# A change to a kernel

A Trainium2 kernel in Tile. Each change is traced through the code before it is run; then its result is given, and at the end why.

## The inputs

From the reference program:

~~~python
D_MODEL = 1024
BATCH = 1
SEQ = 2048
DEPTH = 1
D_MIX = D_MODEL
GLA_WIDTH = D_MIX // 2
GLA_HEADS = 4
GLA_DK = GLA_WIDTH // 2 // GLA_HEADS
GLA_DV = GLA_WIDTH // GLA_HEADS
GLA_RANK = 16
GLA_TAU = 16.0
GLA_CHUNK = 64
DSA_WIDTH = D_MIX - GLA_WIDTH
DSA_HEADS = 8
DSA_DH = DSA_WIDTH // DSA_HEADS
DSA_PATTERN = ((128, 1), (512, 4), (2048, 16))
DSA_BLOCK = 128
REL_BUCKETS = 32
REL_MAX_DIST = 2048
D_FF = 4 * D_MODEL
EPS = 1e-6
NEG = -1e30
IN_SPLITS = (
    GLA_HEADS * GLA_DK,
    GLA_HEADS * GLA_DK,
    GLA_WIDTH,
    GLA_WIDTH,
    GLA_RANK,
    DSA_WIDTH,
    DSA_WIDTH,
    DSA_WIDTH,
)
D_IN = sum(IN_SPLITS)
kernel_name = "hymba_gla_dilated_swa_block"
_drawn_inputs = setup_inputs
def setup_inputs(seed: int = 0) -> dict:
    key = jax.random.key(seed)
    ks = jax.random.split(key, 16)
    f32 = jnp.float32
    nrm = lambda k, shape, scale: jax.random.normal(k, shape, f32) * scale
    return {
        "x": jax.random.normal(ks[0], (BATCH, SEQ, D_MODEL), f32),
        "attn_norm_g": 1.0 + nrm(ks[1], (DEPTH, D_MODEL), 0.02),
        "w_in": nrm(ks[2], (DEPTH, D_MODEL, D_IN), D_MODEL ** -0.5),
        "gla_gate_w2": nrm(ks[3], (DEPTH, GLA_RANK, GLA_HEADS * GLA_DK), GLA_RANK ** -0.5),
        "gla_gate_b": nrm(ks[4], (DEPTH, GLA_HEADS * GLA_DK), 0.1),
        "gla_norm_g": 1.0 + nrm(ks[5], (DEPTH, GLA_WIDTH), 0.02),
        "rel_bias": nrm(ks[6], (REL_BUCKETS, DSA_HEADS), 0.1),
        "w_out": nrm(ks[7], (DEPTH, D_MIX, D_MODEL), D_MIX ** -0.5),
        "mlp_norm_g": 1.0 + nrm(ks[8], (DEPTH, D_MODEL), 0.02),
        "w_ff1": nrm(ks[9], (DEPTH, D_MODEL, D_FF), D_MODEL ** -0.5),
        "w_ff2": nrm(ks[10], (DEPTH, D_FF, D_MODEL), D_FF ** -0.5),
        "final_norm_g": 1.0 + nrm(ks[11], (D_MODEL,), 0.02),
    }
def setup_inputs(seed=0):
    import zlib
    import numpy as np
    out = dict(_drawn_inputs(seed))
    spreads = {}
    factors = {'attn_norm_g': 2.97,
     'gla_gate_b': 3.05,
     'gla_norm_g': 6.558,
     'rel_bias': 6.869,
     'mlp_norm_g': 10.689,
     'final_norm_g': 7.989}
    for name, (base, spread) in spreads.items():
        noise = np.random.default_rng([zlib.crc32(name.encode()), seed]).standard_normal(out[name].shape)
        drawn = base * np.exp(spread * noise) if base else spread * noise
        out[name] = __import__('jax').numpy.asarray(drawn.astype(out[name].dtype))
    for name, factor in factors.items():
        out[name] = (out[name] * factor).astype(out[name].dtype)
    return out
~~~

## The kernel

This version passes the check below. Parts that the changes do not touch are left out, as marked.

~~~python
import math
from contextlib import ExitStack
import numpy as np
import concourse.bass as bass
import concourse.tile as tile
from concourse import mybir
from concourse.masks import make_identity
F32 = mybir.dt.float32
FR = mybir.dt.float32r
I32 = mybir.dt.int32
AF = mybir.ActivationFunctionType
OP = mybir.AluOpType
AX = mybir.AxisListType
S = 2048
D = 1024
NT = S // 128
HT = NT // 2
CH = D // 128
FF = 4096
EPS = 1e-6
BIG = 3e38
NEG = 1e30
GQ, GK, GV, GR, DQ, DK, DV = 0, 256, 512, 1024, 1552, 2064, 2576
DIL = (1, 4, 16)
SLOT = 2112
W1AT = 12
AHEAD, LAG = 3, 2
OTHER = [7, 9, 10, 11, 12, 13] + [14 * k + n for k in (1, 2, 3) for n in (0, 6, 10, 11, 12, 13)]
G0, GE = 8, 56
RELOAD = (10, 11, 12)
BANKS = {"a": 2, "c": 3, "d": 2, "o": 1}
def emit(tc, a, stop=99):
    nc = tc.nc
    V, A, G, T, SP = nc.vector, nc.scalar, nc.gpsimd, nc.tensor, nc.sync
    es = ExitStack()
    const = es.enter_context(tc.tile_pool(name="const", bufs=1))
    up = es.enter_context(tc.tile_pool(name="up", bufs=1))
    psum = es.enter_context(tc.tile_pool(name="psum", bufs=1, space=bass.MemoryType.PSUM))
    dram = es.enter_context(tc.tile_pool(name="dram", bufs=1, space=bass.MemoryType.DRAM))
    def ps(tag):
        return psum.tile([128, 512], F32, name="ps_" + tag, tag=tag, bufs=BANKS[tag])
    def slot(name, dt=F32, n=SLOT):
        return up.tile([128, SLOT], dt, name=name, tag="u", bufs=25)[:, :n]
    def view(t, shape):
        n = int(np.prod(shape))
        names = "abcd"[:len(shape)]
        return t[:, :n].rearrange(f"p ({' '.join(names)}) -> p {' '.join(names)}", **dict(zip(names, shape)))
    def bcast_row(ap, n):
        return bass.AP(tensor=ap.tensor, offset=ap.offset, ap=[[0, 128], [1, n]])
    def mm3(out, sh, sl, mh, ml, first, last):
        T.matmul(out, sh, mh, start=first, stop=False)
        T.matmul(out, sl, mh, start=False, stop=False)
        T.matmul(out, sh, ml, start=False, stop=last)
    def token_rows(ap, c, row, width=D):
        return bass.AP(tensor=ap.tensor, offset=ap.offset + c * 128 * row,
                       ap=[[row, 16], [16 * row, 8], [1, width]])
    A.preload_act_table_set("natural_log_exp_and_others")
    ident = const.tile([128, 128], F32, name="ident")
    make_identity(nc, ident)
    perm = const.tile([128, 128], F32, name="perm")
# ... lines 61 to 63 left out
    pair = const.tile([128, 2], F32, name="pair")
# ... lines 65 to 67 left out
    stats = const.tile([128, 48], F32, name="stats")
    stat_at = [0]
    def stat(n=1):
        if stat_at[0] + n > 48:
            stat_at[0] = 0
        s = stats[:, stat_at[0]:stat_at[0] + n]
        stat_at[0] += n
        return s
    def rstd_of(ssq, width, n=1, bias=eps):
        r = stat(n)
        A.activation(r, ssq, AF.Ln, bias=bias, scale=1.0 / width)
        A.activation(r, r, AF.Exp, scale=-0.5)
        return r
    def normed(src, dst, g):
        ss = stat()
        A.activation(dst, src, AF.Square, accum_out=ss)
        r = rstd_of(ss, D)
        V.scalar_tensor_tensor(dst, src, r, g, op0=OP.mult, op1=OP.mult)
    def split_transposed(src, dst, tags="cd"):
        for q in range(2):
            pv = view(ps(tags[q]), (4, 128))
            for k in range(4):
                T.transpose(pv[:, k, :], src[:, (4 * q + k) * 128:(4 * q + k + 1) * 128], ident)
            oh, ol = dst(q)
            A.activation(oh, pv, AF.Copy)
            V.tensor_tensor(ol, pv, oh.bitcast(F32), op=OP.subtract)
    def T_slots(name, n):
        return [[[view(slot(f"{name}{b}{q}{i}", FR), (4, 512)) for i in range(2)] for q in range(2)] for b in range(n)]
    def T_of(m, t):
        return lambda q: [m[t // 4][q][i][:, :, t % 4 * 128:t % 4 * 128 + 128] for i in range(2)]
    def T_at(m, c, b, cols=slice(0, 512)):
        return [m[b][c // 4][i][:, c % 4, cols] for i in range(2)]
    def log_sigmoid(e, p):
        A.activation(e, p, AF.Abs)
        A.activation(e, e, AF.Exp, scale=-1.0)
        A.activation(e, e, AF.Ln, bias=1.0)
        V.scalar_tensor_tensor(e, p, 0.0, e, op0=OP.min, op1=OP.subtract)
    gqD = dram.tile([2, 128, S], F32, name="gqD")
    gkD = dram.tile([2, 128, S], F32, name="gkD")
    gvD = dram.tile([S, 512], F32, name="gvD")
    srD = dram.tile([S, 512], F32, name="srD")
    glD = dram.tile([S, 256], F32, name="glD")
    qD = [dram.tile([128, 2, S], F32, name=f"qD{p}") for p in range(4)]
    kD = [dram.tile([128, 2, S], F32, name=f"kD{p}") for p in range(4)]
    vD = dram.tile([S, 512], F32, name="vD")
    vN = dram.tile([S, 512], F32, name="vN")
    boD = [[dram.tile([S, 132], F32, name=f"boD{p}_{b}") for b in range(2)] for p in range(4)]
    mixD = dram.tile([S, D], F32, name="mixD")
    hD = dram.tile([S, D], F32, name="hD")
    hTD = dram.tile([2, 7, 128, 4, 512], F32, name="hTD")
    actD = dram.tile([7, 2, FF // 256, 128, 512], F32, name="actD")
    tD = dram.tile([2, FF // 256, 128, 512], F32, name="tD")
    rowD = dram.tile([8, 3, 384], F32, name="rowD")
    rbD = [dram.tile([8, 128, 384], F32, name=f"rbD{d}") for d in range(3)]
    x2 = a["x"].rearrange("o s d -> (o s) d")
    misc = slot("misc")
    gB, gnB, w2b = misc[:, :D], misc[:, D:D + 512], misc[:17, D + 512:D + 768]
    gTs = [misc[:17, D + 768 + 128 * i:D + 896 + 128 * i] for i in range(2)]
    GP = 1056
    xp, bp, acc = slot("xp"), slot("bp"), [slot("acc") for _ in range(3)]
    CX, c11, c12, c21, c22, last = [t[:, GP * q:GP * q + GP] for t in acc for q in range(2)]
    stg_ring = view(last, (4, 264))
    stg_at = [0]
    def stage():
        stg_at[0] = (stg_at[0] + 1) % 4
        return stg_ring[:, stg_at[0]]
    groups = [("dv", DV, 256), ("gr", GR, 264), ("dq", DQ, 128), ("dk", DK, 128), ("dq", DQ + 256, 128),
              ("dk", DK + 256, 128), ("gq", GQ, 128), ("gk", GK, 128), ("gv", GV, 256)]
    NG = len(groups)
    scales = {"dq": -0.125, "gq": 0.125}
    order = (1, 2, 5, 6, 3, 4, 7)
    jobs = [(g, j) for g in range(2 * NG) for j in order]
    w_in = a["w_in"].rearrange("o (c p) n -> p (o c) n", p=128)
    raws = [view(slot("wraw"), (2, 4, 264)) for _ in range(2)]
    combs = [slot("wcomb", FR) for _ in range(3)]
    TF = {j: [slot(f"tb{j}", FR) for _ in range(2 if j < 7 else 1)] for j in order}
    xt = slot("xt")
    TB = {j: [view(t, (4, 512)) for t in TF[j]] for j in order}
    xs = [t[:, D * q:D * q + D] for t in (xp, bp) for q in range(2)] + [c21[:, :D], last[:, :D]]
    xs += [xt[:, D * q:D * q + D] for q in range(2)]
    nTD = dram.tile([7, 128, 4, 512], F32, name="nTD")
    def load_w(g, n, k):
        if g < 2 * NG:
            _, c0, w = groups[g % NG]
            SP.dma_start(raws[n][:, k, :, :w], w_in[:, 4 * k:4 * k + 4, c0 + n * w:c0 + n * w + w])
    def comb(at, w):
        t = view(combs[at % 3], (2, 4, max(w, 256)))
        return [t[:, q, :, :w] for q in range(2)]
    def prep(at):
        if at >= len(jobs):
            return
        g, j = jobs[at]
        kind, _, w = groups[g % NG]
        (a11, a12), (a21, a22) = [[raws[n][:, k, :, :w] for k in range(2)] for n in range(2)]
        hi, lo = comb(at, w)
        src = {1: a11, 2: a12, 5: a21, 6: a21, 3: a12, 4: a22, 7: a21}[j]
        sc = scales.get(kind, 1.0)
        A.activation(hi, src, AF.Copy, scale=sc)
        if sc == 1.0:
            V.tensor_tensor(lo, src, hi.bitcast(F32), op=OP.subtract)
        else:
            V.scalar_tensor_tensor(lo, src, sc, hi.bitcast(F32), op0=OP.mult, op1=OP.subtract)
        if j == 2 and g:
            V.tensor_tensor(a21, a21, a22, op=OP.add)
        if j == 5:
            V.tensor_tensor(a21, a21, a11, op=OP.subtract)
            load_w(g + 1, 0, 0)
            V.tensor_tensor(a12, a12, a21, op=OP.subtract)
        if j == 6:
            V.tensor_tensor(a21, a22, a21, op=OP.subtract)
        if j == 3:
            load_w(g + 1, 0, 1)
        if j == 4:
            load_w(g + 1, 1, 1)
        if j == 7:
            load_w(g + 1, 1, 0)
    def gate(glow, t):
        gT = gTs[t % 2]
        V.memset(gT, 1.0)
        pt = ps("d")
        T.transpose(pt[:16, :128], glow, ident)
        V.tensor_copy(gT[:16], pt[:16, :128])
        pg = ps("d")[:, :256]
        T.matmul(pg, gT, w2b, start=True, stop=True)
        e = stage()[:, :256]
        log_sigmoid(e, pg)
        SP.dma_start(glD[t * 128:t * 128 + 128], e)
    def outputs(g):
        return (c11, (c12, c22)[g % 2], c21, (c22, c12)[g % 2])
    def finish(g, n, k, i):
        kind, c0, w = groups[g % NG]
        tb = 2 * (g // NG) + k
        c = outputs(g)[2 * n + k]
        if w == 128:
            tk = slice(512 * tb, 512 * tb + 512)
            if kind in ("gq", "gk"):
                SP.dma_start((gqD if kind == "gq" else gkD)[n, :, tk], c[:, :512])
                return
            pr = (c0 - (DQ if kind == "dq" else DK)) // 128 + n
            hi = c[:, 512:1024].bitcast(FR)
            A.activation(hi, c[:, :512], AF.Copy)
            V.tensor_tensor(c[:, :512], c[:, :512], hi.bitcast(F32), op=OP.subtract)
            SP.dma_start((qD if kind == "dq" else kD)[pr][:, :, tk], view(c, (2, 512)))
            return
        t = 4 * tb + i
        tk = slice(t * 128, t * 128 + 128)
        s = c[:, i * w:i * w + w]
        if kind == "gr":
            j = n * w
            m = min(w, 512 - j)
            sg = stage()[:, :m]
            log_sigmoid(sg, s[:, :m])
            A.activation(sg, sg, AF.Exp)
            V.tensor_tensor(s[:, :m], sg, s[:, :m], op=OP.mult)
            G.tensor_tensor(s[:, :m], s[:, :m], gnB[:, j:j + m], op=OP.mult)
            SP.dma_start(srD[tk, j:j + m], s[:, :m])
            if m < w:
                gate(s[:, m:w], t)
            return
        j = n * w
        if kind == "dv":
            SP.dma_start(token_rows(vN[:, j:], t, 512, w), s)
        if i == 3:
            SP.dma_start((vD if kind == "dv" else gvD)[512 * tb:512 * tb + 512, j:j + w].rearrange("(i p) n -> p i n", i=4),
                         c[:, :4 * w].rearrange("p (i n) -> p i n", i=4))
    banks, held = [0], {}
    def product(at, i):
        g, j = jobs[at]
        kind, _, w = groups[g % NG]
        two = w == 256
        e = i % 2 if two else 0
        if e == 0:
            held[j, i] = ps("acao"[banks[0] % 4])
            banks[0] += 1
        p = held[j, i - e]
        B, W = TB[j], comb(at, w)
        n = w
        if w == 128:
            n = 512
            for c in range(4):
                mm3(p, W[0][:, c], W[1][:, c], B[0][:, c], B[1][:, c], c == 0, c == 3)
        else:
            q = p[:, e * w:e * w + w]
            tk = slice(i * 128, i * 128 + 128)
            for c in range(4):
                mm3(q, B[0][:, c, tk], B[1][:, c, tk], W[0][:, c], W[1][:, c], c == 0, c == 3)
        def rest():
            if two and e == 0:
                return
            m = n * (1 + e)
            X, c11, c12, c21, c22 = [v[:, (i - e) * n:(i - e) * n + m] for v in (CX, *outputs(g))]
            q = p[:, :m]
            if kind == "dq":
                q, ix, i11, i12, i21, i22 = [v.rearrange(f"p (c {o}) -> p c r i", c=4, i=8) for v, o in
                                             ((q, "r i"), *((v, "i r") for v in (X, c11, c12, c21, c22)))]
            else:
                ix, i11, i12, i21, i22 = X, c11, c12, c21, c22
            def done(*which):
                for t in range(i - e, i + 1):
                    for n, k in which:
                        finish(g, n, k, t)
            if j == 1:
                A.activation(ix, q, AF.Copy)
            elif j == 2:
                V.tensor_tensor(i11, q, ix, op=OP.add)
                done((0, 0))
            elif j == 5:
                A.activation(i22, q, AF.Copy)
            elif j == 6:
                V.tensor_tensor(ix, q, ix, op=OP.add)
                V.tensor_tensor(c12, X, c22, op=OP.add)
            elif j == 3:
                V.tensor_tensor(i12, q, i12, op=OP.add)
                done((0, 1))
            elif j == 4:
                A.activation(i21, q, AF.Copy)
            else:
                V.tensor_tensor(ix, q, ix, op=OP.add)
                V.tensor_tensor(c21, c21, X, op=OP.add)
                V.tensor_tensor(c22, c22, X, op=OP.add)
                done((1, 1), (1, 0))
        return rest
    def bias_rows():
        rb, oh, rbo = xp[:33, :8], view(xp[:33, 8:], (3, 384)), view(bp[:8], (3, 384))
        SP.dma_start(rb[:32], a["rel_bias"])
        V.memset(rb[32:33], NEG)
        V.tensor_scalar(rb[:32], rb[:32], -1.0, None, op0=OP.mult)
        SP.dma_start(oh, a["c_onehot"])
        for d in range(3):
            p = ps("o")
            T.matmul(p[:8, :384], rb, oh[:, d], start=True, stop=True)
            V.tensor_copy(rbo[:, d], p[:8, :384])
        SP.dma_start(rowD, rbo)
    def spread_bias(d, h):
        row = rowD[h:, d]
        tc.keep_in_program_order(
            SP.dma_start(rbD[d][h:h + 2].rearrange("h p n -> p h n"),
                         bass.AP(tensor=row.tensor, offset=row.offset, ap=[[0, 128], [3 * 384, 2], [1, 384]])))
    def split(hi, lo, src):
        A.activation(hi, src, AF.Copy)
        V.tensor_tensor(lo, src, hi.bitcast(F32), op=OP.subtract)
    def x_load(t, dst):
        SP.dma_start(dst, x2[t * 128:t * 128 + 128])
    X = {}
    def x_stat(t):
        ss = stat()
        A.activation(TF[4][0][:, :D], xs[t], AF.Square, accum_out=ss)
        r, X[t] = stat(), stat()
        V.tensor_scalar(r, ss, 1.0 / D, EPS, op0=OP.mult, op1=OP.add)
        G.tensor_tensor(X[t], r, mhalf, op=OP.pow)
    def x_scale(t):
        for cs in (slice(0, 512), slice(512, D)) if t == 0 else (slice(0, D),):
            V.scalar_tensor_tensor(xs[t][:, cs], xs[t][:, cs], X[t], gB[:, cs], op0=OP.mult, op1=OP.mult)
    def transposed(xt, last=None, pin=False, by=ident):
        out = []
        for q in range(2):
            pv = view(ps("cd"[q]), (4, 128))
            for k in range(4):
                of = xt[:, (4 * q + k) * 128:(4 * q + k + 1) * 128]
                ins = T.transpose(pv[:, k, :], last if last is not None and 4 * q + k == 7 else of, by)
                if pin and q + k == 0:
                    tc.keep_in_program_order(ins)
            out.append(pv)
        return out
    def parts(j, i):
        return [v[:, :, i * 128:i * 128 + 128] for v in TB[j]]
    def kept(t, pv):
        for q in range(2):
            A.activation(view(xs[t][:, 512 * q:], (4, 128)), pv[q], AF.Copy)
    def first_half(t, pv):
        i = t % 4
        b11, b21 = [view(xs[i][:, 512 * q:], (4, 128)) for q in range(2)]
        if t < 4:
            split(*parts(1, i), pv[0])
            split(*parts(2, i), pv[1])
            return
        t1, t2 = [view(xs[t][:, 512 * q:], (4, 128)) for q in range(2)]
        V.tensor_tensor(t1, pv[0], b11, op=OP.subtract)
        V.tensor_tensor(t2, pv[1], t1, op=OP.subtract)
        split(*parts(5, i), t1)
        split(*parts(6, i), t2)
        split(*parts(3, i), pv[1])
    def sixth_sum(i):
        b21, t2 = [view(xs[k][:, 512:], (4, 128)) for k in (i, i + 4)]
        V.tensor_tensor(b21, b21, t2, op=OP.subtract)
        split(*parts(4, i), b21)
    def last_sums(i):
        b11, t2 = view(xs[i], (4, 128)), view(xs[i + 4][:, 512:], (4, 128))
        V.tensor_tensor(b11, t2, b11, op=OP.subtract)
        if i == 3:
            TF[7].append(left[0])
            TB[7].append(view(TF[7][1], (4, 512)))
    def second_half():
        b = [view(bp[:, 512 * q:], (4, 128)) for q in range(4)]
        for i in range(4):
            for k in range(2):
                x_load(8 + 4 * k + i, xp[:, D * k:D * k + D])
            yield
            for k in range(2):
                xt = xp[:, D * k:D * k + D]
                ss = stat()
                tc.keep_in_program_order(A.activation(bp[:, :D], xt, AF.Square, accum_out=ss))
                r = rstd_of(ss, D)
                V.scalar_tensor_tensor(xt, xt, r, gB, op0=OP.mult, op1=OP.mult)
            yield
            for k in range(2):
                for q, pv in enumerate(transposed(xp[:, D * k:], pin=True, by=perm)):
                    A.activation(b[2 * k + q], pv, AF.Copy)
                yield
            (b11, b21, b12, b22), (t2, t4, t3) = b, [view(xp[:, 512 * q:], (4, 128)) for q in range(3)]
            V.tensor_tensor(b12, b12, b11, op=OP.subtract)
            V.tensor_tensor(t2, b22, b12, op=OP.subtract)
            for j, v in ((2, b21), (1, b11), (5, b12), (6, t2), (3, b22), (4, t4), (7, t3)):
                if j == 5:
                    yield
                    V.tensor_tensor(t4, b21, t2, op=OP.subtract)
                    V.tensor_tensor(t3, t2, b11, op=OP.subtract)
                SP.dma_start(nTD[j - 1][:, :, i * 128:i * 128 + 128], v)
            yield
    pairs, outs = {}, {}
    def pin(ins, h):
        if h == 0:
            tc.keep_in_program_order(ins)
    def load_head(h):
        pr, hh = divmod(h, 2)
        t = pairs[h] = [slot("qs", FR, S)]
        pin(SP.dma_start(t[0].bitcast(F32), qD[pr][64 * hh:64 * hh + 64].rearrange("r d s -> (r d) s")), h)
        yield
        for part in range(2):
            t.append(slot(f"k{part + 1}", FR, S))
            rows = kD[pr][64 * hh:64 * hh + 64, part]
            pin(SP.dma_start(t[-1].bitcast(F32), bass.AP(tensor=rows.tensor, offset=rows.offset,
                                                         ap=[[2 * S, 64], [0, 2], [1, S]])), h)
            yield
    def reload(n):
        j, cs = order[n // 2], slice(1024 * (n % 2), 1024 * (n % 2) + 1024)
        t = (xp, bp)[n // 2 % 2][:, cs]
        SP.dma_start(t, nTD[j - 1].rearrange("p c s -> p (c s)")[:, cs])
        def rest():
            hi, lo = [v[:, cs] for v in TF[j]]
            tc.keep_in_program_order(A.activation(hi, t, AF.Copy))
            V.tensor_tensor(lo, t, hi.bitcast(F32), op=OP.subtract)
            if n + 4 < 14:
                back.append(reload(n + 4))
        return rest
    with tc.manual_schedule(engines={nc.tensor.engine, nc.vector.engine, nc.scalar.engine, nc.gpsimd.engine}):
        x_load(0, xs[0])
        g1, one = c11[:1, :D], CX[:1, :128]
        A.dma_start(g1, a["attn_norm_g"])
        V.memset(one, 1.0)
        load_w(0, 0, 0)
        x_load(1, xs[1])
        load_w(0, 0, 1)
        x_load(2, xs[2])
        x_load(3, xs[3])
        load_w(0, 1, 0)
        load_w(0, 1, 1)
        for t in range(4, 8):
            x_load(t, xs[t])
        SP.dma_start(gnB, bcast_row(a["gla_norm_g"], 512))
        SP.dma_start(w2b[:16], a["gla_gate_w2"].rearrange("o r k -> (o r) k"))
        SP.dma_start(w2b[16:17], a["gla_gate_b"])
        x_stat(0)
        for q in range(2):
            p = ps("a")
            T.matmul(p, one, g1[:, 512 * q:512 * q + 512], start=True, stop=True)
            V.tensor_copy(gB[:, 512 * q:512 * q + 512], p)
        x_scale(0)
        prep(0)
        def turned(t):
            return transposed(xs[t], by=perm)
        x_stat(1)
        pv0 = turned(0)
        split(*parts(1, 0), pv0[0])
        x_scale(1)
        split(*parts(2, 0), pv0[1])
        rest = product(0, 0)
        prep(1)
        x_stat(2)
        rest()
        pv1 = turned(1)
        kept(0, pv0)
        x_scale(2)
        first_half(1, pv1)
        rest = product(1, 0)
        x_stat(3)
        pv2 = turned(2)
        rest()
        kept(1, pv1)
        a21, a22 = [raws[1][:, k, :, :256] for k in range(2)]
        V.tensor_tensor(a21, a21, a22, op=OP.add)
        x_scale(3)
        x_stat(4)
        first_half(2, pv2)
        rests = [product(at, 1) for at in (0, 1)]
        pv3 = turned(3)
        for rest in rests:
            rest()
        kept(2, pv2)
        x_scale(4)
        x_stat(5)
        first_half(3, pv3)
        rests = [product(at, 2) for at in (0, 1)]
        pv4 = turned(4)
        for rest in rests:
            rest()
        kept(3, pv3)
        x_scale(5)
        prep(2)
        x_stat(6)
        first_half(4, pv4)
        for at in (0, 1):
            product(at, 3)()
        pv = turned(5)
        prep(3)
        prep(4)
        x_stat(7)
        x_scale(6)
        product(2, 0)()
        product(3, 0)()
        first_half(5, pv)
        pv = turned(6)
        product(4, 0)()
        x_scale(7)
        product(2, 1)()
        first_half(6, pv)
        product(3, 1)()
        pv = turned(7)
        product(4, 1)()
        first_half(7, pv)
        for at in (2, 3, 4):
            product(at, 2)()
        left = combs[2:]
        rest = product(2, 3)
        combs[2] = slot("wcomb", FR)
        prep(5)
        sixth_sum(0)
        rest()
        sixth_sum(1)
        rests = [product(at, 3) for at in (3, 4)]
        prep(6)
        for rest in rests:
            rest()
        sixth_sum(2)
        sixth_sum(3)
        for i in range(4):
            last_sums(i)
        for i in range(4):
            split(*parts(7, i), view(xs[i], (4, 128)))
    other, back = second_half(), []
    for at in range(5, len(jobs)):
        g = jobs[at][0]
        if at + 2 > 6:
            prep(at + 2)
        if at in (7 * NG - 7, 7 * NG - 6):
            back.extend(reload(2 * (at - 7 * NG + 7) + k) for k in range(2))
        for i in range(4 if groups[g % NG][2] > 128 else 1):
            product(at, i)()
        if back and at >= 7 * NG - 5:
            back.pop(0)()
            back.pop(0)()
        if at in OTHER:
            next(other)
        if at == len(jobs) - 14:
            heads = load_head(0)
        if at in (len(jobs) - 13, len(jobs) - 10, len(jobs) - 9):
            next(heads)
        if at == 7 * NG + 3:
            bias_rows()
        if 7 * NG + 8 <= at < 7 * NG + 44 and at % 3 == 0:
            spread_bias(2 - (at - 7 * NG - 8) // 12, (at - 7 * NG - 8) // 3 % 4 * 2)
    if stop <= 1:
        es.close()
        return
    def load_v(pr, br, later=lambda n, f, *args: f(*args)):
        vt = view(slot("v"), (NT, 130))
        G.memset(vt[:, :, 0:130:129], 1.0)
        v = vt[:, :, 1:129]
        src = vD[:, pr * 128:pr * 128 + 128]
        if br == 0:
            SP.dma_start(v, src.rearrange("(t p) n -> p t n", p=128))
        elif br == 1:
            w = src.rearrange("(b x r i) n -> b x i r n", b=4, r=4, i=8)
            for b in range(4):
                later(b, lambda b: [SP.dma_start(v[:, 4 * b + r], w[b, :, :, r]) for r in range(4)], b)
        else:
            SP.dma_start(v, vN[:, pr * 128:pr * 128 + 128].rearrange("(p r) n -> p r n", r=16))
        return vt
    nb = [None, None, None]
    def load_bias(d):
        n = 256 if d < 2 else 128
        t = slot(f"nb{d}")
        nb[d] = view(t, (8, n))
        if d == 2:
            nb.append(view(t[:, 1024:], (4, 256)))
        for h in range(8):
            base = rbD[d][h]
            dst = nb[2][:, h] if d == 2 else nb[3][:, h % 4]
            SP.dma_start(dst, bass.AP(tensor=base.tensor, offset=base.offset + 127 + (256 - n),
                                      ap=[[383, 128], [1, n]]))
            if d == 0:
                G.tensor_copy(nb[0][:, h].rearrange("p (w r i) -> p w r i", w=2, r=16),
                              dst.rearrange("p (w i r) -> p w r i", w=2, r=16))
            elif d == 1:
                G.tensor_copy(nb[1][:, h].rearrange("p (w j i) -> p w j i", w=8, j=4),
                              dst.rearrange("p (w i j) -> p w j i", w=8, j=4))
    packed = {}
    def pack_q(h, br, part):
        if part == 0:
            packed[h, br] = slot("qp", FR, S)
        src, dst = pairs[h][0], packed[h, br]
        if br == 1:
            dst = dst[:, 512 * part:512 * part + 512].rearrange("e (r i) -> e i r", r=4)
            src = src[:, 512 * part:512 * part + 512].rearrange("e (i r) -> e i r", r=4)
        else:
            dst = dst.rearrange("e (r i) -> e r i", r=16)[:, 4 * part:4 * part + 4]
            src = src.rearrange("e (i r) -> e r i", r=16)[:, 4 * part:4 * part + 4]
        G.tensor_copy(dst, src)
    def windows(br, n):
        step = (1, 4, 1)[br]
        if br == 2:
            return (n, [0]) if n < 15 else (n - 1, [1])
        return (n, [0]) if n < step else (n - step, [0, 1])
    def k_cols(t, br, first):
        if br == 0:
            return t[:, 128 * first:128 * first + 256]
        if br == 1:
            b, r = divmod(first, 4)
            return t.rearrange("p (x r i) -> p r x i", r=4, i=8)[:, r, 16 * b:16 * b + 32, :]
        return t.rearrange("p (x r i) -> p r x i", r=16, i=8)[:, first:first + 2]
    turn = [0]
    ring = {}
    def work(name):
        i = ring.get(name, 0)
        ring[name] = (i + 1) % 4
        return ring[name + "s"][:, i]
    class Unit:
        def __init__(self, b, ns):
            self.b, self.ns = b, ns
            self.blocks = []
        def scores(self):
# ... lines 609 to 611 left out
            O = self.b.O
            pe = work("pe")
            each = 2 if br < 2 else 1
            for at in range(0, len(self.ns), 2):
                sp = ps("c")
                rest = []
                for e, n in enumerate(self.ns[at:at + 2]):
                    first, used = windows(br, n)
                    q, s = qs[:, 128 * n:128 * n + 128], sp[:, 256 * e:256 * e + 256]
                    T.matmul(s, q, k_cols(k1, br, first), start=True, stop=False)
                    yield
                    T.matmul(s, q, k_cols(k2, br, first), start=False, stop=True)
                    w = 128 * len(used)
                    s = s[:, 128 * used[0]:128 * used[0] + w]
                    p = pe[:, 128 * each * (at + e):128 * each * (at + e) + w]
                    rest.append((n, s, p, w, used, first))
                    if e == 0:
                        yield
                for n, s, p, w, used, first in rest:
                    bias = nb[br][:, h, :] if w == 256 or br == 2 else nb[br][:, h, 128:]
                    nm = O[:, n, 130 + h % 2:131 + h % 2]
                    V.tensor_tensor_reduce(p, s, bias, scale=1.0, scalar=BIG, op0=OP.add, op1=OP.min, accum_out=nm)
                    A.activation(p, p, AF.Exp, bias=nm, scale=-1.0)
                    for i, u in enumerate(used):
                        self.blocks.append((p[:, 128 * i:128 * i + 128], n,
                                            first + ((1, 4, 1)[br] if br < 2 else 1) * u, u == used[0], u == used[-1]))
                yield
        def transpose(self):
            pb = ps("d")
            for i, (src, _, _, _, _) in enumerate(self.blocks):
                T.transpose(pb[:, i * 128:i * 128 + 128], src, ident)
                if i < len(self.blocks) - 1:
                    yield
            w = 128 * len(self.blocks)
            self.pt = work("pt")
            turn[0] ^= 1
# ... lines 648 to 652 left out
        def values(self):
            hh = self.b.h % 2
            cols = slice(hh * 65, hh * 65 + 65)
            for i, (_, n, blk, first, last) in enumerate(self.blocks):
                if n % 4 == 0 and first:
                    self.b.opsum = view(ps("a"), (4, 65))
                T.matmul(self.b.opsum[:, n % 4], self.pt[:, i * 128:i * 128 + 128], self.b.v[:, blk, cols],
                         start=first, stop=last)
                if n % 4 == 3 and last:
                    V.tensor_copy(self.b.O[:, n - 3:n + 1, cols], self.b.opsum)
                yield
    class Branch:
        pass
    def store_branch(pr, br, O, half=1):
        dst = boD[pr][br - 1]
        if br == 1:
            bs = slice(2 * half, 2 * half + 2)
            issue_later(2 - half, dst.rearrange("(b p r) n -> p b (r n)", b=4, r=4)[:, bs],
                        O.rearrange("p (b r) n -> p b (r n)", b=4)[:, bs])
        else:
            issue_later(3, dst.rearrange("(p r) n -> p (r n)", r=16), O.rearrange("p r n -> p (r n)"))
    small = const.tile([128, 96], F32, name="small")
    def combine_load(pr, half):
        ts, u = slice(8 * half, 8 * half + 8), slot("cmb")
        R = [view(u[:, 1056 * b:], (8, 132)) for b in range(2)]
        for b in range(2):
            SP.dma_start(R[b], boD[pr][b].rearrange("(t p) n -> p t n", p=128)[:, ts])
        return R
    def combine(pr, t0, n, loaded, X):
        ts = slice(t0, t0 + n)
        R = [outs[pr, 0][:, ts], *[r[:, t0 % 8:t0 % 8 + n] for r in loaded]]
        at = (small if t0 < 8 else gst["small"])[:, t0 // 4 % 2 * 48 if n == 4 else 0:]
        E, Z, M = view(at, (3, n, 2)), view(at[:, 6 * n:], (2, n, 2)), view(at[:, 10 * n:], (n, 2))
        nm = [r[:, :, 130:132] for r in R]
        den = [r[:, :, 0:130:129] for r in R]
        W = X if pr == 3 else G
        tc.keep_in_program_order(V.tensor_tensor(M, nm[0], nm[1], op=OP.min))
        V.tensor_tensor(M, M, nm[2], op=OP.min)
# ... lines 691 to 718 left out
    def issue_later(n, *args):
        due.append((clock[0] + n, args))
    def issue(now):
        clock[0] = now
        for x in [x for x in due if x[0] <= now]:
            due.remove(x)
            SP.dma_start(*x[1])
# ... lines 726 to 753 left out
    def gla_load(t):
        if t < NT:
            tk = slice(t * 128, t * 128 + 128)
            SP.dma_start(gst["g"][t % 2], glD[tk])
            SP.dma_start(gst["gq"][t % 2], gqD.rearrange("j p s -> p j s")[:, :, tk])
            SP.dma_start(gst["gk"][t % 2], gkD.rearrange("j p s -> p j s")[:, :, tk])
    def gla_load_v(t):
        if t < NT:
            tk = slice(t * 128, t * 128 + 128)
            SP.dma_start(gst["gv"][t % 2], gvD[tk])
            SP.dma_start(gst["sr"][t % 2], srD[tk])
    def gla_decay(t):
        g, ep, em = gst["g"][t % 2], gst["ep"][t % 2], gst["em"][t % 2]
        pb = view(ps("o"), (2, 256))
        for j in range(2):
            T.matmul(pb[:, j, :130], g[:, j * 128:j * 128 + 128], gst["rT"], start=True, stop=True)
        A.activation(ep, pb[:, :, :130], AF.Exp)
        A.activation(em, pb[:, :, :128], AF.Exp, scale=-1.0)
# ... lines 772 to 777 left out
    def gla_scores(t):
        em, pa = gst["em"][t % 2], view(ps("o"), (4, 128))
        for j in range(2):
            T.matmul(pa[:, 2 * j:2 * j + 2], em[:, j], gst["eq"][t % 2][:, j], start=True, stop=True)
        V.copy_predicated(gst["AT"], gst["cm"][:, None, :].to_broadcast([128, 4, 128]), pa)
    def gla_steps():
# ... lines 784 to 787 left out
        for t in range(NT):
# ... lines 789 to 795 left out
            for j in range(2):
                for s in range(2):
                    h, oh = 2 * j + s, po[:, j, s * 128:s * 128 + 128]
                    T.matmul(oh, eq[:, j, s], st[:, j], start=True, stop=False)
                    T.matmul(oh, at[:, h], gv[:, h * 128:h * 128 + 128], start=False, stop=True)
            A.activation(o.rearrange("p (j s) e -> p j (s e)", s=2), po, AF.Copy)
            for h in range(4):
# ... lines 803 to 820 left out
            if more:
                pi, w = view(ps("o"), (2, 256)), gst["w"][1 - t % 2]
                for j in range(2):
                    T.matmul(pi[:, j], kn[:, j], gv[:, j * 256:j * 256 + 256], start=True, stop=True)
                for s in range(2):
                    r = slice(64 * s, 64 * s + 64)
# ... lines 827 to 831 left out
    WO = []
    def load_wo(n):
        for c in range(len(WO), len(WO) + n):
            raw = slot("woraw")[:, :D]
            w = view(slot("wo", FR), (2, D))
            SP.dma_start(raw, wo[:, c])
            A.activation(w[:, 0], raw, AF.Copy)
            V.tensor_tensor(w[:, 1], raw, w[:, 0].bitcast(F32), op=OP.subtract)
            WO.append(w)
    list(heads)
    for part in range(4):
# ... lines 843 to 850 left out
    def alternate(*streams):
        streams = list(streams)
        while streams:
            for x in list(streams):
                if next(x, streams) is streams:
                    streams.remove(x)
    def before(b):
        pr, hh = divmod(b.h, 2)
        if (pr, b.br) not in outs:
            outs[pr, b.br] = view(slot(f"O{b.br}"), (NT, 132))
        b.head, b.O = pairs[b.h], outs[pr, b.br]
    def after(b):
        pr, hh = divmod(b.h, 2)
        if hh and b.br:
            store_branch(pr, b.br, b.O)
        if hh and pr < 3:
            vs[pr + 1, b.br] = load_v(pr + 1, b.br, lambda n, *f: at_unit(clock[0] + AHEAD + 1 + 2 * n, *f))
    units = []
    plan = {}
    def at_unit(n, *f):
        plan.setdefault(n, []).append(f)
    got, running = {}, {}
    def combine_at(pr, t0, n, at, steps):
        if at is not None:
            at_unit(at + AHEAD, lambda: got.update({(pr, t0 // 8): combine_load(pr, t0 // 8)}))
        def step():
            if (pr, t0) not in running:
                running[pr, t0] = combine(pr, t0, n, got[pr, t0 // 8], V if pr == 3 and t0 % 8 else G)
            next(running[pr, t0], None)
        for k in steps:
            at_unit(k + AHEAD, step)
    for pr in range(4):
# ... lines 883 to 885 left out
        for hh, br in seq:
            b = Branch()
            b.h, b.br = 2 * pr + hh, br
            m = 4 if br == 2 else 2
            first = len(units)
            if br:
                for part in range(4) if first else ():
                    at_unit(first - 4 + part, pack_q, b.h, br, part)
            if br == 2 and first:
                pieces = load_head(b.h)
                for n in (13, 11, 8):
# ... lines 897 to 900 left out
            if (pr, br) != (3, 0):
                for n in range(0, NT, m):
                    units.append(Unit(b, range(n, n + m)))
            elif hh:
                for n in range(0, NT, 4):
# ... lines 906 to 910 left out
    NU = len(units)
# ... lines 912 to 914 left out
    for k in range(-AHEAD, NU + LAG):
# ... lines 916 to 930 left out
        alternate(pv, sc, tr)
        if k >= G0 and (k - G0) * GE // 100 > (k - G0 - 1) * GE // 100:
            next(gla, None)
        if 0 <= k - LAG:
            u = units[k - LAG]
            if u.ns[-1] == NT - 1:
                after(u.b)
            elif u.ns[-1] == HT - 1 and u.b.h % 2 and u.b.br == 1:
                store_branch(u.b.h // 2, 1, u.b.O, 0)
    for _ in gla:
# ... lines 941 to 950 left out
    bb, tb = slot("bb"), slot("tb")
    rb, TF, TB = [slot("rb")], {}, {}
    def norm_to_T(src, dst, t):
        normed(src, dst, gM)
# ... lines 955 to 959 left out
        if k == 0:
            return
        (b11, b21, b12, b22), (t2, t4, t3) = b, [view(tb[:, 512 * q:], (4, 128)) for q in range(3)]
        V.tensor_tensor(b12, b12, b11, op=OP.subtract)
        V.tensor_tensor(t2, b22, b12, op=OP.subtract)
        V.tensor_tensor(t4, b21, t2, op=OP.subtract)
        V.tensor_tensor(t3, t2, b11, op=OP.subtract)
        for j, v in ((1, b11), (2, b21), (5, b12), (6, t2), (3, b22), (4, t4), (7, t3)):
            SP.dma_start(hTD[half, j - 1][:, :, i * 128:i * 128 + 128], v)
    turns = [0]
    def reload(j, half, t=None):
        if t is None:
            t = rb[turns[0] % len(rb)]
            turns[0] += 1
        SP.dma_start(t[:, :2048], hTD[half, j - 1].rearrange("p c s -> p (c s)"))
        def rest():
            if j not in TF:
                TF[j] = [slot(f"hb{j}", FR) for _ in range(2)]
                TB[j] = [view(v, (4, 512)) for v in TF[j]]
            for cs in (slice(0, 1024), slice(1024, 2048)):
                split(*[v[:, cs] for v in TF[j]], t[:, cs])
                yield
        return rest()
    def mix_T(t):
        u = view(slot("mx"), (2, D))
        to = D - 128 if t < 8 else D
        for cs in (slice(0, 512), slice(512, to)) if t in (0, 4) else (slice(0, to),):
            SP.dma_start(u[:, 0, cs], mixD[t * 128:t * 128 + 128, cs])
        if t not in tiles[:2]:
            SP.dma_start(u[:, 1], x2[t * 128:t * 128 + 128])
        m = view(slot("mT", FR), (2, CH, 128))
        for q, pv in enumerate(transposed(u[:, 0], outs[3, 0][:, t, 1:129] if t < 8 else None)):
            split(*[m[:, i, 4 * q:4 * q + 4] for i in range(2)], pv)
        return u, m
    w1 = a["w_ff1"].rearrange("o (c p) n -> p (o c) n", p=128)
    NP = FF // 256
    jobs1 = [(g, j) for g in range(2 * NP) for j in order]
    raw1, combs1, acc1 = [], [], []
    def load_w1(g):
        if g < 2 * NP:
            if len(raw1) < 2:
                raw1.append(view(slot("w1raw"), (CH, 256)))
            g0 = g % NP * 256
            SP.dma_start(raw1[g % 2], w1[:, :, g0:g0 + 256])
    def prep1(at):
        if at >= len(jobs1):
            return
        g, j = jobs1[at]
# ... lines 1008 to 1010 left out
        r = raw1[g % 2]
        (a11, a12), (a21, a22) = [[r[:, 4 * k:4 * k + 4, n * 128:n * 128 + 128] for k in range(2)] for n in range(2)]
        c = combs1[at % 4]
        split(c[:, 0], c[:, 1], {1: a11, 2: a12, 5: a21, 6: a21, 3: a12, 4: a22, 7: a21}[j])
        if j == 2:
            V.tensor_tensor(a21, a21, a22, op=OP.add)
        if j == 5:
            V.tensor_tensor(a21, a21, a11, op=OP.subtract)
            V.tensor_tensor(a12, a12, a21, op=OP.subtract)
        if j == 6:
            V.tensor_tensor(a21, a22, a21, op=OP.subtract)
        if j == 7:
            load_w1(g + 2)
    tags = list("acdcadco")
    def bank():
        tags.append(tags.pop(0))
        return ps(tags[-1])
    def product1(at):
# ... lines 1029 to 1035 left out
        B, W = TB[j], combs1[at % 4]
        for c in range(4):
            mm3(p, W[:, 0, c], W[:, 1, c], B[0][:, c], B[1][:, c], c == 0, c == 3)
        def square(v):
            A.activation(v, v, AF.Relu)
            A.activation(v, v, AF.Square)
        def store(q, n, v):
            q.dma_start(actD[n - 1, half, gh], v)
# ... lines 1044 to 1069 left out
    tiles = [8 * half + i + 4 * k for half in range(2) for i in range(4) for k in range(2)]
# ... lines 1071 to 1073 left out
    for at, t in enumerate(tiles):
# ... lines 1075 to 1096 left out
        if at in RELOAD:
            back.append(reload(order[at - RELOAD[0]], 0))
        if at == W1AT:
            load_w1(0)
# ... lines 1101 to 1107 left out
    phases = [(j, half) for j in order2 for half in range(2)]
    raw_a, comb_a, raw_b, comb_b, sums = [], [], [], [], {}
    def load_a(n):
        if n < 4 * len(phases):
            j, half = phases[n // 4]
            if len(raw_a) < 2:
                raw_a.append(view(slot("ra"), (4, 512)))
            SP.dma_start(raw_a[n % 2], actD[j - 1, half, 4 * (n % 4):4 * (n % 4) + 4].rearrange("c p s -> p c s"))
    def prep_a(n):
        if n >= 8 * len(phases):
            return
        if len(comb_a) < 3:
            comb_a.append(view(slot("ca", FR), (2, 2, 512)))
        c = comb_a[n % 3]
        split(c[:, 0], c[:, 1], raw_a[n // 2 % 2][:, n % 2 * 2:n % 2 * 2 + 2])
        if n % 2:
            load_a(n // 2 + 2)
    def load_b(n):
        if n >= 56:
            return
        j, c = order2[n // 8], 2 * (n % 8)
        if len(raw_b) < 2:
            raw_b.append(view(slot("rb2"), (2, 2, 512)))
        pairs2 = tD.rearrange("k c p s -> k p c s")
        of = {(k, m): w2[:, 2 * c + k:2 * c + k + 3:2, 512 * m:512 * m + 512] for k in range(2) for m in range(2)}
        kept = [pairs2[k][:, c:c + 2] for k in range(2)]
        for at, v in enumerate({1: [of[0, 0]], 2: [of[1, 0]], 5: [of[0, 1], of[0, 0]], 6: [of[1, 1], kept[0]],
                                3: [of[1, 1]], 4: [of[1, 0], kept[1]], 7: [of[1, 1], of[0, 1]]}[j]):
            SP.dma_start(raw_b[n % 2][:, at], v)
    def prep_b(n):
        if n >= 56:
            return
        j, c = order2[n // 8], 2 * (n % 8)
        if len(comb_b) < 8:
            comb_b.append(view(slot("cb", FR), (2, 2, 512)))
        v, r = comb_b[n % 8], raw_b[n % 2]
        if j in (5, 6, 4, 7):
            V.tensor_tensor(r[:, 0], r[:, 0], r[:, 1], op=OP.subtract)
        if j in (5, 6):
            SP.dma_start(tD.rearrange("k c p s -> k p c s")[j - 5][:, c:c + 2], r[:, 0])
        split(v[:, 0], v[:, 1], r[:, 0])
        load_b(n + 2)
    def load_h(v, half, t, n):
        rows = hD[1024 * half + 512 * t:1024 * half + 512 * t + 512, 512 * n:512 * n + 512]
        SP.dma_start(v, rows.rearrange("(i p) n -> p i n", p=128))
    def output(C, half, t, i, last=False):
        scr = sums["scr"][:, 512 * (i % 4):512 * (i % 4) + 512]
        ss, part = stat(2), stat()
        for n in range(2):
# ... lines 1157 to 1166 left out
    def taken(ph, i, p):
        j, half = phases[ph]
        R = sums.setdefault(half, {})
        if j == 1 and i == 0:
            R["X"] = view(slot("sumX"), (4, 512))
            for name, t, n in (("a", 0, 0), ("b", 0, 1), ("d", 1, 1)):
                R[name] = view(slot("sum" + name), (4, 512))
                load_h(R[name], half, t, n)
        if "scr" not in sums:
            sums["scr"] = slot("scr")
        X, ca, cb, cd = [R[k][:, i] for k in "Xabd"]
        def add(x, y):
            V.tensor_tensor(x, x, y, op=OP.add)
# ... lines 1180 to 1199 left out
        else:
            add(ca, p)
            add(cd, p)
            output([ca, cd], half, 1, i, ph == len(phases) - 1 and i == 3)
    def mm2(p, n, c, i):
        l, r = comb_a[n % 3], comb_b[n % 8]
        tk = slice(i * 128, i * 128 + 128)
        mm3(p, l[:, 0, c, tk], l[:, 1, c, tk], r[:, 0, c], r[:, 1, c], n % 8 == 0 and c == 0, n % 8 == 7 and c == 1)
    tc.keep_in_program_order(SP.dma_start(gF, bcast_row(a["final_norm_g"], D)))
    rb.append(slot("rb"))
    back = [*back, reload(order[3], 0), reload(order[4], 0), reload(order[5], 0, slot("rt"))]
    load_w1(1)
    for at in range(7):
# ... lines 1213 to 1216 left out
        if at == 1:
            back.append(reload(order[6], 0))
        prep1(at + 2)
        product1(at)
    first, parts_at = 7 * (NP - 1), {}
    for n in range(14):
        parts_at.setdefault(first + 1 + n * 4 // 5, []).append(n // 2)
    halves, begun = {}, set()
    for at in range(7, len(jobs1)):
        if at == first - 2:
            halves.update({n: reload(order[n], 1) for n in range(2)})
        prep1(at + 2)
        product1(at)
        for n in parts_at.get(at, ()):
            next(halves[n])
            if n in begun and n + 2 < 7:
                halves[n + 2] = reload(order[n + 2], 1)
            begun.add(n)
        if at == len(jobs1) - 6:
            for n in range(2):
                load_b(n)
                load_a(n)
        if at in (len(jobs1) - 4, len(jobs1) - 2):
            n = (at + 4 - len(jobs1)) // 2
            prep_b(n)
            prep_a(n)
    BAT = {1: 0, 2: 1, 4: 2, 5: 3, 7: 4, 9: 5, 10: 6, 12: 7}
    left = None
    for ph, (j, half) in enumerate(phases):
        P = [bank() for _ in range(4)]
        for k in range(8):
# ... lines 1248 to 1253 left out
            elif at in BAT:
                prep_b(8 * (ph // 2 + half) + BAT[at])
            if left and k < 4:
                taken(ph - 1, k, left[k])
            if ph < len(phases) - 1 or k < 5:
                for c in range(2):
                    for i in range(4):
                        mm2(P[i], n, c, i)
        left = P
    for i in range(4):
        for k in range(5, 8):
            for c in range(2):
                mm2(left[i], 8 * len(phases) - 8 + k, c, i)
        taken(len(phases) - 1, i, left[i])
    es.close()
def _order():
    r, i = np.divmod(np.arange(128), 8)
    return 16 * i + r
def _buckets(dist):
    n = np.maximum(dist, 0)
    large = 16 + (np.log(np.maximum(n, 1) / 16) / math.log(2048 / 16) * 16).astype(np.int32)
    return np.where(n < 16, n, np.minimum(large, 31)).astype(np.int32)
# ... lines 1276 to 1289 left out
_INS = ["x", "attn_norm_g", "w_in", "gla_gate_w2", "gla_gate_b", "gla_norm_g", "rel_bias", "w_out",
        "mlp_norm_g", "w_ff1", "w_ff2", "final_norm_g"]
def build(nc, inputs, stop=99):
    arrays, aps = {}, {}
    for name in _INS:
        arrays[name] = np.ascontiguousarray(inputs[name])
    arrays.update(_constants())
    for name, v in arrays.items():
        aps[name] = nc.dram_tensor(name, v.shape, mybir.dt.from_np(v.dtype), kind="ExternalInput").ap()
    aps["out"] = nc.dram_tensor("out", (1, S, D), F32, kind="ExternalOutput").ap()
    with tile.TileContext(nc, schedule_with_timeline_sim=True) as tc:
        emit(tc, aps, stop)
    return arrays
def kernel(**inputs):
    import concourse.bacc as bacc
    from concourse.bass_utils import run_bass_kernel_spmd
    nc = bacc.Bacc("TRN2", target_bir_lowering=False, num_devices=1)
    arrays = build(nc, inputs)
    r = run_bass_kernel_spmd(nc, [arrays], core_ids=[0])
    return r.results[0]["out"]
~~~

## The check

Each version is built for the chip and then run in the instruction-level simulator with its race detector on. The run must end, and the outputs must be finite and agree with the reference within bounds. A version can fail by a data race, a semaphore race, a deadlock, NaN or inf, wrong values, a read of memory that it has not written, or a refusal by the build. The simulator fills memory that was never written with NaN and refuses most reads of bytes that still belong to an earlier tile. Tile gives a tile its slot at its first write; tiles of one tag take their slots in the order in which the code first writes them, while other ready work may be reordered; a deadlock over slots is found when the kernel is built.

## Change 1, to the kernel above

~~~diff
--- before.py
+++ after.py
@@ -153,7 +153,7 @@
     def comb(at, w):
         t = view(combs[at % 3], (2, 4, max(w, 256)))
         return [t[:, q, :, :w] for q in range(2)]
-    def prep(at):
+    def prep(at, sums=True):
         if at >= len(jobs):
             return
         g, j = jobs[at]
@@ -169,7 +169,7 @@
             V.scalar_tensor_tensor(lo, src, sc, hi.bitcast(F32), op0=OP.mult, op1=OP.subtract)
         if j == 2 and g:
             V.tensor_tensor(a21, a21, a22, op=OP.add)
-        if j == 5:
+        if j == 5 and sums:
             V.tensor_tensor(a21, a21, a11, op=OP.subtract)
             load_w(g + 1, 0, 0)
             V.tensor_tensor(a12, a12, a21, op=OP.subtract)
@@ -350,13 +350,11 @@
     def sixth_sum(i):
         b21, t2 = [view(xs[k][:, 512:], (4, 128)) for k in (i, i + 4)]
         V.tensor_tensor(b21, b21, t2, op=OP.subtract)
-        split(*parts(4, i), b21)
+    def sixth_part(i):
+        split(*parts(4, i), view(xs[i][:, 512:], (4, 128)))
     def last_sums(i):
         b11, t2 = view(xs[i], (4, 128)), view(xs[i + 4][:, 512:], (4, 128))
         V.tensor_tensor(b11, t2, b11, op=OP.subtract)
-        if i == 3:
-            TF[7].append(left[0])
-            TB[7].append(view(TF[7][1], (4, 512)))
     def second_half():
         b = [view(bp[:, 512 * q:], (4, 128)) for q in range(4)]
         for i in range(4):
@@ -473,12 +471,16 @@
             rest()
         kept(3, pv3)
         x_scale(5)
-        prep(2)
+        prep(2, sums=False)
         x_stat(6)
         first_half(4, pv4)
         for at in (0, 1):
             product(at, 3)()
         pv = turned(5)
+        (a11, a12), (a21, a22) = [[raws[n][:, k, :, :256] for k in range(2)] for n in range(2)]
+        V.tensor_tensor(a21, a21, a11, op=OP.subtract)
+        load_w(1, 0, 0)
+        V.tensor_tensor(a12, a12, a21, op=OP.subtract)
         prep(3)
         prep(4)
         x_stat(7)
@@ -497,28 +499,39 @@
         first_half(7, pv)
         for at in (2, 3, 4):
             product(at, 2)()
-        left = combs[2:]
-        rest = product(2, 3)
+        TF[7].append(combs[2])
+        TB[7].append(view(TF[7][1], (4, 512)))
+        rests = [product(2, 3)]
         combs[2] = slot("wcomb", FR)
         prep(5)
         sixth_sum(0)
-        rest()
         sixth_sum(1)
-        rests = [product(at, 3) for at in (3, 4)]
+        sixth_part(0)
+        rests += [product(at, 3) for at in (3, 4)]
+        sixth_part(1)
+        sixth_sum(2)
+        sixth_sum(3)
+        sixth_part(2)
+        rests[0]()
+        sixth_part(3)
+        for rest in rests[1:]:
+            rest()
+        rests = [product(5, i) for i in range(4)]
         prep(6)
+        for i in range(4):
+            last_sums(i)
+            if i % 2:
+                rests[i]()
+            split(*parts(7, i), view(xs[i], (4, 128)))
+        rests = [product(6, i) for i in range(4)]
+        prep(7)
         for rest in rests:
             rest()
-        sixth_sum(2)
-        sixth_sum(3)
-        for i in range(4):
-            last_sums(i)
-        for i in range(4):
-            split(*parts(7, i), view(xs[i], (4, 128)))
+        prep(8)
     other, back = second_half(), []
-    for at in range(5, len(jobs)):
+    for at in range(7, len(jobs)):
         g = jobs[at][0]
-        if at + 2 > 6:
-            prep(at + 2)
+        prep(at + 2)
         if at in (7 * NG - 7, 7 * NG - 6):
             back.extend(reload(2 * (at - 7 * NG + 7) + k) for k in range(2))
         for i in range(4 if groups[g % NG][2] > 128 else 1):
~~~

### Trace

1. Hunks in order.
 - `prep(at, sums=True)` and `if j == 5 and sums`: the two V subtractions and `load_w(g + 1, 0, 0)` become optional. Touches `raws`.
 - `sixth_sum` loses its split, and a new `sixth_part(i)` writes `TB[4]` from `xs[i][:, 512:]`. `last_sums` loses the append to `TF[7]`.
 - `prep(2, sums=False)`, with the three statements placed after `turned(5)`: `raws[0]`, `raws[1]`.
 - `TF[7].append(combs[2])` moves ahead of `product(2, 3)`. The rests of products 2 to 4 at i = 3 move later. Products 5 and 6 and preps 7 and 8 enter the manual block. `last_sums(i)` and `split(*parts(7, i), ...)` are now interleaved. Touches tag `u`, PSUM tags `a`, `o`, `c`, and `c21`.
 - The main loop starts at 7 and always calls `prep(at + 2)`.

2. Moved sums of job 2. `prep(2)` reads `src = a21` into `combs[2]`. Then `a21 -= a11`, the load of a11 for g = 1, and `a12 -= a21`. Does anything read a21 or a12 between the old and the new place? `x_stat(6)`, `first_half(4, pv4)`, `product(at, 3)` and `turned(5)` touch `xs`, TF and combs only. `prep(3)` (j = 6) reads a21 after the sums, and `prep(4)` (j = 3) reads a12. `load_w(1, 0, 0)` overwrites `raws[0][:, 0]` after the subtraction that reads a11. The new slices have width 256, the width of group 0. The values are unchanged, and the moved V operations have SBUF float32 operands as before.

3. `TF[7][1]`. `TF[7].append(combs[2])` names the old third comb tile, and `product(2, 3)` calls `comb(2, w)` before `combs[2] = slot("wcomb", FR)`. So product 2 still reads the old tile. The later `parts(7, i)` write follows those matmuls and is a tracked write after read. `prep(5)` uses 5 % 3 = 2, the new tile. This is the same pairing as before.

4. PSUM banks by `"acao"[banks[0] % 4]`, group 0 with two i per bank. Allocations: 0 a, 1 c, 2 a, 3 o, then (2,0) a, (3,0) c, (4,0) a, (2,2) o, (3,2) a, (4,2) c. New: (5,0) takes a (count 10), (5,2) takes o (11), (6,0) takes a (12), (6,2) takes c (13). Can T wait for a bank whose reader stands behind it? The a bank at 10 reuses that of (4,0), released by `product(4, 1)()`. The o bank at 11 needs the rest of (2,3), which is `rests[0]()`, before `product(5, i)`. The a bank at 12 needs the rest of (3,3), in `rests[1:]`. Tag c has three buffers, and all its earlier readers are already issued. No cycle arises over PSUM.

5. Rests of product 5. Even i returns at once, so calling only `rests[1]` and `rests[3]` is complete. j = 4 runs `A.activation(i21, q, AF.Copy)` into `c21[:, 0:512]`, then `c21[:, 512:1024]`. But `xs[4] = c21[:, :D]`. Is that still read? `last_sums(0)` reads `xs[4][:, 512:]`, and it precedes both rests. The first half of `xs[4]`, t1, was consumed in `first_half(4)`. No stale value follows. The j = 5, 6, 3 rests run in that order, so `c22` is written before `c12 = X + c22`, and `c12` before the j = 3 addition.

6. `sixth_part(i)` against `last_sums(i)`. `sixth_sum(i)` changes `xs[i][:, 512:]`, and `sixth_part(i)` reads exactly that afterwards. `last_sums(i)` changes `xs[i][:, :512]`. Those columns do not overlap.

7. Slots of tag `u`, `bufs=25`. The block now writes `parts(7, 0)` earlier relative to the other sums. Is a slot free for the first write of `TF[7][0]`? Tiles first written by then and still live are:
 - misc 1 (gB, gnB, w2b);
 - xp and bp 2;
 - acc 3;
 - raws 2;
 - combs[0], combs[1] and the old combs[2] 3;
 - TF for j = 1, 2, 5, 6, 3, 4 at two each, 12;
 - xt 1;
 - the new `wcomb` from `prep(5)` 1.
 The sum is 1 + 2 + 3 + 2 + 3 + 12 + 1 + 1 = 25. `TF[7][0]` is the 26th, while 25 exist.

8. Which tile can free a slot? The old combs[2] is held as `TF[7][1]`. misc serves `gate` and the gB scaling, xp and bp serve `second_half`, and acc and raws serve all groups. combs[0] and combs[1] serve later preps, and TF[1] to TF[6] serve the products of later groups. The only tile that ends here is xt, which carries `xs[6]` and `xs[7]`. Its last reads are `t2 = view(xs[i + 4][:, 512:], (4, 128))` in `last_sums(2)` and `last_sums(3)`. Before the change all four `last_sums` ran first and the four splits to `parts(7, i)` came after. That agrees with the constant 25: xt was released just before `TF[7][0]` was first written.

9. The new loop by hand. Trip i = 0: V runs `last_sums(0)`, reading `xs[4]`. Then A runs `A.activation(hi, src, AF.Copy)` with hi in `TF[7][0]`, its first write, which needs xt's slot. V's next instruction is `V.tensor_tensor(lo, src, hi.bitcast(F32), ...)`, which needs that hi. Trip i = 1: `last_sums(1)`, then `rests[1]()`, then the split. Trip i = 2: `last_sums(2)` reads `xs[6]`. Trip i = 3: `last_sums(3)` reads `xs[7]`, and only then can xt go.

10. Could the later V reads be moved ahead of the waiting subtraction? The code is inside `tc.manual_schedule(engines={tensor, vector, scalar, gpsimd})`, which names both V and A, so their instructions keep the order written. The Trainium skill describes the VectorE and ScalarE queues as strict FIFO too. The circle is: A's hi of `parts(7, 0)` waits for the release of xt; the release waits for V's `last_sums(3)`; that stands behind V's lo of `parts(7, 0)`; and that waits for A's hi. Other streams cannot break it, since the SP loads hold no tile that ends here.

11. Correction check on step 7: might one of the 24 older tiles be unwritten at that time? `TF[4][0]` is written by `x_stat`, `TF[4][1]` by `sixth_part(0)`, `TF[3]` by `first_half(4)`, acc[2] by the load of `xs[5]`, and the new comb by `prep(5)`. All are written before the loop. The left-out lines 61 to 67 stand beside const tiles, before any named `slot` use; a slot taken there would only tighten the count. The count stands.

12. Remaining places. `prep(7)` writes comb 1, last read by `product(4, 3)`. `prep(8)` writes comb 2, read by product 5. Both are tracked and earlier in T's order. `prep(8)` adds a22 to the a21 that `prep(6)` reloaded by `load_w(1, 1, 0)`. `OTHER` begins at 7, so starting the loop at 7 skips no `next(other)`. The old loop's preps 7 and 8 for at = 5 and 6 are replaced one for one.

13. Weighing. Values, banks and the aliasing of `c21` hold. The single fault is over slots: the 26th tile of a 25-slot tag is first written on A, and then read on V, ahead of the last two reads of the only tile that can yield. It does not depend on timing, because both engines' order is fixed. The forecast is a deadlock over slots, found at build. The remaining doubt is whether the manual schedule lets V's later sums pass.

Verdict before the run: it deadlocks (chance of passing: 5 in 100).

### Result

The version deadlocked.

~~~text
DeadlockException: Deadlock detected!
Tile tb7_136 (needed by I-691, InstActivation from kernel.py::307) is waiting for a slot of tag 'u' of pool 'up' (bufs=25); all of that tag's slots are held by acc_116, acc_117, acc_118, bp_115, misc_113, tb1_124, tb1_125, tb2_126, tb2_127, tb3_132, tb3_133, tb4_134, tb4_135, tb5_128, tb5_129, tb6_130, tb6_131, wcomb_121, wcomb_122, wcomb_123, wcomb_590, wraw_119, wraw_120, xp_114, xt_137.
If the tiles on a line above must be live at the same time, raise bufs= for their tag or give some of them another tag.
  line 1320, in kernel: arrays = build(nc, inputs)
  line 1313, in build: with tile.TileContext(nc, schedule_with_timeline_sim=True) as tc:
~~~

## Trying a fix

Steps 7 to 10 found it: `tb7_136` is `TF[7][0]`, the 26th tile, and I-691 is its first write in `split(*parts(7, i), ...)`. The 25 holders include `xt_137`, which `last_sums(2)` and `last_sums(3)` still read. All four `last_sums` must precede the first split.

~~~diff
--- before.py
+++ after.py
@@ -521,4 +521,5 @@
         for i in range(4):
             last_sums(i)
+        for i in range(4):
             if i % 2:
                 rests[i]()
~~~

With two loops, V reaches the last reads of `xt` before A first writes `TF[7][0]`, so its slot comes free and 25 tiles remain live. The rests of product 5 still follow every read of `xs[4]` in `c21` and precede product 6, so banks and values keep their order. What remains is a second fault behind the deadlock, in the moved sums or in preps 7 and 8; the recount shows none. Chance of passing: 90 in 100.

The patched version passed the check.

The run confirms that the patched version builds and agrees with the reference; it was not run on a chip. The patch cures the fault for the check. "All four `last_sums` must precede the first split" is too strong: `last_sums(2)` and `last_sums(3)` must for xt's slot, and `last_sums(0)` for the value that `parts(7, 0)` takes. `last_sums(1)` need only precede its own split: it reads `xs[5]` in `last`, which the rests of product 5 do not write. Given up is the interleaving of sums and splits.

## Why change 1 failed

A tile takes its slot at its first write, so with every slot held that write waits for the last access, read or write, of a tile that ends. This rule is Tile's, as the check states it. If a fixed engine order puts that access behind the write, nothing can proceed. Before the change, the loop of all four `last_sums` stood ahead of the loop of splits and so protected these lines.

On a chip. The build stops while the instructions are being ordered, so no program exists and nothing reaches a chip.

The trace in hindsight. The forecast was right by the real cause. Steps 7 to 10 decided it.

Step 2 is false where it says the calls "touch `xs`, TF and combs only": `product(at, 3)()` also writes `CX` and `c11` and starts stores through `finish`, and `x_stat` writes `stats`; PSUM banks are written too. None of these is `raws`, so its result stands.

The result settles the doubt in step 13: the later vector sums do not pass the waiting one. It also bears out step 11, whose "24 older tiles" are in fact 25: all of them did hold slots. The patched version's pass agrees with steps 2 to 6 and 12, which found no second fault in the rest of the change.

To carry over. When a split or other first write of a new tile is moved ahead of other work under a manual schedule, count the tag's live tiles. If no slot is free, check that no last access, read or write, of the tile whose slot it needs stands behind that write, or behind an instruction that waits for that write, on an engine that must keep its order.
